# A change to a kernel

A Trainium2 kernel in raw Bass. Each change is traced through the code before it is run; then its result is given, and at the end why.

## The inputs

From the reference program:

~~~python
D_MODEL = 1024
BATCH = 1
SEQ = 512
DEPTH = 1
DEC_BATCH = 8
DEC_SEQ = 1
PAST_LEN = 2048
PAGE_SIZE = 128
MLA_HEADS = 16
Q_LORA = 384
KV_LORA = 256
NOPE_DIM = 64
ROPE_DIM = 32
V_DIM = 64
ROPE_THETA = 10000.0
Q_BLOCK = 128
SM_SCALE = 1.0 / math.sqrt(NOPE_DIM + ROPE_DIM)
SSM_EXPAND = 2
D_INNER = SSM_EXPAND * D_MODEL
SSM_HEAD_DIM = 64
SSM_HEADS = D_INNER // SSM_HEAD_DIM
SSM_GROUPS = 8
HEADS_PER_GROUP = SSM_HEADS // SSM_GROUPS
D_STATE = 128
CONV_W = 4
CONV_DIM = D_INNER + 2 * SSM_GROUPS * D_STATE
SSD_CHUNK = 128
D_FF = 4 * D_MODEL
EPS = 1e-6
IN_SPLITS = (Q_LORA, KV_LORA, ROPE_DIM, D_INNER, CONV_DIM, SSM_HEADS, D_MODEL, D_MODEL)
D_IN_PROJ = sum(IN_SPLITS)
kernel_name = "hybrid_mla_ssd_gated_decode_step"
~~~

The reference program's inputs, by name, type and shape:

~~~text
x_prompt: float32 [1, 512, 1024]
x_sample: float32 [8, 1, 1024]
cache_kv_latent: float32 [1, 160, 128, 256]
cache_k_rope: float32 [1, 160, 128, 32]
state_ssm: float32 [1, 8, 32, 64, 128]
state_conv: float32 [1, 8, 3, 4096]
page_table: int32 [8, 16]
w_in: float32 [1, 1024, 8896]
g_pre_mix: float32 [1, 1024]
g_q: float32 [1, 384]
w_uq: float32 [1, 384, 16, 96]
g_kv: float32 [1, 256]
w_uk: float32 [1, 256, 16, 64]
w_uv: float32 [1, 256, 16, 64]
w_conv: float32 [1, 4, 4096]
b_conv: float32 [1, 4096]
dt_bias: float32 [1, 32]
a_log: float32 [1, 32]
d_skip: float32 [1, 32]
g_ssm: float32 [1, 2048]
w_br_attn: float32 [1, 1024, 1024]
w_br_ssm: float32 [1, 2048, 1024]
w_out: float32 [1, 1024, 1024]
g_post_mix: float32 [1, 1024]
g_pre_mlp: float32 [1, 1024]
w_up: float32 [1, 1024, 4096]
w_down: float32 [1, 4096, 1024]
g_post_mlp: float32 [1, 1024]
~~~

## The kernel

This version passes the check below. Parts that the changes do not touch are left out, as marked.

~~~python
import numpy as np
import concourse.bass as bass
from concourse import mybir
from contextlib import ExitStack
F32 = mybir.dt.float32
F32R = mybir.dt.float32r
I32 = mybir.dt.int32
ALU = mybir.AluOpType
ACT = mybir.ActivationFunctionType
AX = mybir.AxisListType
P = 128
D_MODEL, SEQ, NB = 1024, 512, 8
T = SEQ + NB
HALF = T // 2
PAST, PAGE = 2048, 128
HEADS, Q_LORA, KV_LORA, NOPE, ROPE, V_DIM = 16, 384, 256, 64, 32, 64
D_INNER, SSM_HEADS, GROUPS, STATE, CONV_W = 2048, 32, 8, 128, 4
HPG = SSM_HEADS // GROUPS
CONV_DIM = D_INNER + 2 * GROUPS * STATE
# ... lines 20 to 25 left out
KT = D_MODEL // P
TOKT = 65
# ... lines 28 to 30 left out
RAWW = 3 + SEQ + 4 * NB
CONVW = RAWW - 3
SAMP0 = SEQ + 3
IN_LIN = ["x0", "x1", "b", "c", "z0", "z1"]
# ... lines 35 to 46 stand in the diff
PRE_LIN = ["bcx", "misc", "q0", "q1", "q2", "kv0", "kv1"]
PRE_CH = ["misc", "q0", "q1", "q2", "kv0", "kv1"]
ROW_GATES = [["gb0"], ["gb1"], ["gb2"], ["gb3"], ["gb4"], ["gb5"], ["gb6"], ["gb7"]]
GATES_BEFORE = [sum(len(names) for names in ROW_GATES[:b]) for b in range(NB + 1)]
LIN_C = len(PRE_LIN)
LIN_D = LIN_C + len(FIRST_LIN) + 7 * len(STEADY_LIN) + len(LAST_LIN)
# ... lines 53 to 65 left out
class Place:
    def __init__(self, index, slot, turn):
        self.index, self.slot, self.turn = index, slot, turn
    def next(self):
        return Place(self.index + 1, 1 - self.slot, self.turn + self.slot)
# ... lines 71 to 74 left out
def c_place(base, first, steady, last, i, name):
    if i == 0:
        return fixed(base + first.index(name))
    start = base + len(first)
    if i == GROUPS:
        return fixed(start + 7 * len(steady) + last.index(name))
    return fixed(start + (i - 1) * len(steady) + steady.index(name))
def row_lin(b, name):
# ... lines 83 to 89 stand in the diff
    return c_place(CH_C, FIRST_CH, STEADY_CH, LAST_CH, i, name)
class Chain:
    def __init__(self, eng, sem):
        self.eng, self.sem, self.base, self.local, self.i, self.per = eng, sem, 0, 0, 0, 0
    def link(self, ins):
        self.local += 1
        ins.then_inc(self.sem, 1)
        self.eng.wait_ge(self.sem, self.i * self.per + (self.base + self.local))
# ... lines 98 to 104 left out
SMALL = {}
ARENA = 18836
DMA_SCRATCH = 1024
SEMAPHORES = """w_loaded0 w_loaded1 w_split sa_quarter w_used w_hi_done dve_chain act_chain lin_done lin_free
# ... lines 109 to 115 stand in the diff
    bias_row top_row m_row m_col s_own s_mix p_tr p_row o_lat o_row o_sum o_done olat_hi_s olat_ready ov_hi ov_ready mg_val mg_hi mg_ready
    x_sum act_low acc_zero mix_sum x2_sum acc_sum mix_sq x_again n_stat n_diag x2_val x2_sq h_val h_hi h_ready relu_a f_hi f_ready acc_sq y_val y_out""".split()
def _lay_small():
    at = 0
    for name, n in (("gpre", 8), ("gq", 3), ("gkv", 2), ("gssm", 16), ("gpost", 8), ("gpremlp", 8),
                    ("gpostmlp", 8), ("dskip", 16), ("dtbias", 1), ("alog", 1), ("conv", 8 * 4 * 5)):
        SMALL[name] = (at, n)
        at += n
    return at
N_SMALL = _lay_small()
def build_layer(nc, d, o):
    ctx = ExitStack()
    with ctx:
        def sb(name, shape, dt=F32):
            return ctx.enter_context(nc.sbuf_tensor(name, shape, dt))
# ... lines 131 to 140 left out
        o_attn = sb("o_attn", [P, KT, SEQ])
# ... lines 142 to 146 left out
        ident = sb("ident", [P, P])
# ... lines 148 to 158 left out
        sdec_all = sb("sdec_all", [P, GROUPS, 2, 16])
        dtx = sb("dtx", [P, 2, NB])
# ... lines 161 to 168 left out
        st = sb("st", [P, 3, 8])
        diag_flat = sb("diag", [P, T])
        diag = diag_flat[:, :].rearrange("p (c t) -> p c t", c=8)
# ... lines 172 to 177 stand in the diff
        at = [0]
        def part(n, pat=None, **kw):
            v = arena[:, at[0]:at[0] + n]
            at[0] += n
            assert at[0] <= ARENA, at[0]
# ... lines 183 to 190 left out
        at[0] = 0
        raw = part(4 * RAWW, "p (k t) -> p k t", k=4)
        Kt = part(2 * T, "p (h t) -> p h t", h=2)
        xc = part(4 * CONVW, "p (k t) -> p k t", k=4)
        cacc_flat = part(4 * CONVW)
        cacc = cacc_flat.rearrange("p (k t) -> p k t", k=4)
        sC = cacc_flat[:, 0:NB * STATE].rearrange("p (b n) -> p b n", b=NB)
        assert 4 * CONVW >= NB * STATE + 2 * T
        early = at[0] - 2 * T
        sga_early = arena[:, early:at[0] + 2 * T].rearrange("p (k t) -> p k t", k=4)
# ... lines 201 to 207 stand in the diff
        rtmp = arena[:, at[0] + 16:at[0] + 16 + T]
        late = at[0] + 16
        Mt = part(512, "p (h l) -> p h l", h=HPG)
# ... lines 211 to 214 left out
        V = part(512, "p (c v) -> p c v", c=NCH)
        Pq = part(1024, "p (u s) -> p u s", u=2)
        PT = part(512)
        sS = part(2048, "p (t b n) -> p t b n", t=2, b=NB)
        Qt = part(2 * T, "p (h t) -> p h t", h=2)
        at[0] = 0
        kT = [arena[:, a:a + PAGES * KPAGE].rearrange("p (j c) -> p j c", j=PAGES) for a in (0, late)]
        at[0] = PAGES * KPAGE
        kr = o_attn[:, :, :].rearrange("p k t -> p (k t)").rearrange("p (j c) -> p j c", j=PAGES)
# ... lines 224 to 236 left out
        assert at[0] <= early
        assert late + PAGES * KPAGE <= ARENA - 2 * T
        at[0] = ARENA - 2 * T
        sga_late = part(2 * T, "p (k t) -> p k t", k=2)
        def sga_of(m):
            if m < 4:
                return sga_early[:, m, :]
            return sga_mid[:, m - 4, :] if m < EARLY else sga_late[:, m - EARLY, :]
        tg = diag_flat
        at[0] = 0
        x2 = part(KT * T, "p (k t) -> p k t", k=KT)
        etmp = arena[:, at[0]:at[0] + 2 * T].rearrange("p (k t) -> p k t", k=2)
        mix = part(KT * T, "p (k t) -> p k t", k=KT)
# ... lines 250 to 255 stand in the diff
        Pb = ctx.enter_context(nc.psum_tensor("Pb", [P, 4, 512], F32))
        def small_of(name, k=0):
            a, _ = SMALL[name]
            return small[:, bass.ds(k + a, 1)] if not isinstance(k, int) else small[:, a + k:a + k + 1]
        def lin_cols(pl, lo=0, hi=P):
            return lin[lo:hi, pl.slot, :, 0:HALF]
# ... lines 262 to 267 left out
        def spread(ap2, n):
            p_, a_ = ap2.shape
            return ap2.rearrange("p (a o) -> p a o", o=1).to_broadcast([p_, a_, n])
# ... lines 271 to 273 left out
        S = {n: sem(n) for n in SEMAPHORES}
        block = ctx.enter_context(nc.Block())
        @block.sync
        def _(sp):
# ... lines 278 to 314 left out
            sp.wait_ge(S["xc_ready"], 4 * GROUPS)
# ... lines 316 to 332 left out
            sp.wait_ge(S["st_out0"], 16 * GROUPS)
            sp.wait_ge(S["st_out1"], 16 * GROUPS)
# ... lines 335 to 353 left out
            sp.wait_ge(S["lin_free"], LIN_OV)
# ... lines 355 to 362 left out
        def _(pool):
# ... lines 364 to 383 left out
            for k in range(KT):
# ... lines 385 to 387 left out
                else:
                    pool.wait_ge(S["x2_sum"], k)
                    pool.tensor_tensor(sqsum[:, 0, :], sqsum[:, 0, :], sq2[:, k, :], ALU.add).then_inc(S["x2_sum"], 1)
# ... lines 391 to 393 left out
        def _(pe):
            def free_slot(pl):
                if not isinstance(pl.index, int) or pl.index >= 2:
                    pe.wait_ge(S["lin_free"], pl.index - 1)
# ... lines 398 to 400 left out
            def linear(pl, ch, offs, rhs, opens=True, between=None, rhs_ready=None, at_turn=None, low_ready=None):
                if opens:
                    pe.wait_ge(S["w_hi_done"], ch.index + 1)
                free_slot(pl)
                n = len(offs)
                def passes(k, of):
                    off, (rh, rl) = offs[k], rhs[k]
                    for w, r, p in of:
                        r = (rh, rl)[r]
                        for hf in range(2):
                            mm = pe.matmul(lin[:, pl.slot, hf, 0:HALF], w[:, ch.slot, off:off + P],
# ... lines 412 to 424 left out
                elif opens:
                    pe.wait_ge(S["w_split"], ch.index + 1)
                if between:
                    between()
                for k in range(n):
                    mm = passes(k, ((w_lo, 0, 2),))
                mm.then_inc(S["lin_done"], 1)
# ... lines 432 to 435 left out
            def statistics(out, src, n):
                for c in range(8):
                    for k in range(n):
                        mm = pe.matmul(out[:, c:c + 1], src[:, k, TOKT * c:TOKT * (c + 1)], ones[:, 0:1],
                                       start=(k == 0), stop=(k == n - 1))
                return mm
            def broadcast_stat(pl):
                free_slot(pl)
                for hf in range(2):
                    mm = pe.matmul(lin[:, pl.slot, hf, 0:HALF], ones[0:TOKT, :], diag[0:TOKT, 4 * hf:4 * hf + 4, :],
                                   start=True, stop=True)
                mm.then_inc(S["lin_done"], 1)
# ... lines 448 to 475 left out
            def group(i):
                has_in = not (isinstance(i, int) and i == GROUPS)
                has_rest = not (isinstance(i, int) and i == 0)
# ... lines 479 to 487 left out
                def value_rows():
                    ch, pl = c_chunk(i, "UKV"), c_lin(i, "uv")
                    free_slot(pl)
                    for c in range(NCH):
                        for k in range(2):
# ... lines 493 to 496 left out
                            for n, (x, w) in enumerate(((a, wh), (a, wl), (b, wh))):
                                mm = pe.matmul(lin[:, pl.slot, 0, c * P:(c + 1) * P], x, w,
                                               start=(k == 0 and n == 0), stop=(k == 1 and n == 2))
                    mm.then_inc(S["lin_done"], 1)
                def latent_queries():
                    ch, pl = c_chunk(i, "UKV"), c_lin(i, "ql")
                    free_slot(pl)
                    pe.wait_ge(S["lin_free"], c_lin(i, "uq1").index + 1)
                    for k in range(2):
                        out = lin[:, pl.slot, 0, 16 * k:16 * k + 16]
                        for n, (w, r) in enumerate(((w_hi, qbd_hi), (w_hi, qbd_lo), (w_lo, qbd_hi))):
                            mm = pe.matmul(out, w[:, ch.slot, 256 + k * P:384 + k * P], r[:, :],
                                           start=(n == 0), stop=(n == 2))
                    mm.then_inc(S["lin_done"], 1)
                if not has_rest:
# ... lines 512 to 524 left out
                    pe.matmul(Pb[:, 1, :], ones[0:32, :], diag_flat[0:32, 0:SSM_HEADS * 16], start=True, stop=True
                              ).then_inc(S["sdec_mm"], 1)
# ... lines 527 to 533 left out
                def scores(u):
# ... lines 535 to 539 left out
                    pe.matmul(Pb[:, pb, q * P:(q + 1) * P], ident_r[:, :], amask_r[:, :],
                              start=False, stop=True).then_inc(S["scores"], 1)
                def transposes(u):
                    q, pb = u % 4, u % 2
                    pe.wait_ge(S["prob_ready"], g * 8 + (u + 1))
# ... lines 545 to 547 left out
                def values(u):
                    h, q, pb = u // 4, u % 4, u % 2
                    pe.wait_ge(S["pt_ready"], g * 8 + (u + 1))
                    for j in range(q + 1):
                        mm = pe.matmul(Pb[64 * h:64 * h + 64, pb, 0:P], V[:, j, 64 * h:64 * h + 64],
                                       PT[:, j * P:(j + 1) * P], start=(j == 0), stop=(j == q))
                    mm.then_inc(S["pv_done"], 1)
                def scan_front(c):
# ... lines 556 to 562 left out
                    pe.matmul(lin[:, pl.slot, 1, 3 * P:4 * P], xc[:, 2, tok], xc[:, 3, tok],
                              start=True, stop=True).then_inc(S["lin_done"], 1)
                def scan_back(c):
                    pe.wait_ge(S["lin_free"], c_lin(i, f"sA{c}").index + 1)
# ... lines 567 to 575 left out
                def first_scores():
                    pe.wait_ge(S["q_ready"], g * 2 + 2)
                    pe.wait_ge(S["lin_free"], c_lin(i - 1, "uv").index + 1)
                    scores(0)
                if g == 0:
                    pe.wait_ge(S["rows_ready"], 1)
                    pe.wait_ge(S["sdec_ready"], 1)
# ... lines 583 to 608 stand in the diff
                    if c < NCH - 1:
                        scores(u + 2)
                    values(u + 1)
# ... lines 612 to 616 left out
                if has_in:
                    queries(0)
                def spread_root():
                    pe.wait_ge(S["g_diag"], g + 1)
                    for hf in range(2):
                        mm = pe.matmul(Pb[:, hf, 0:HALF], ones[0:TOKT, :], diag[0:TOKT, 4 * hf:4 * hf + 4, :],
                                       start=True, stop=True)
                    mm.then_inc(S["g_spread"], 1)
# ... lines 625 to 647 left out
            def row_scores(b):
# ... lines 649 to 654 left out
                pe.matmul(lin[0:1, pl.slot, 0, 0:32], snb[64:96, 2:3], qpb[64:96, 2, :], start=False, stop=True
                          ).then_inc(S["lin_done"], 1)
# ... lines 657 to 663 left out
                for q in range(4):
                    rows_q = slice(32 * q, 32 * q + 32)
                    for n in range(4):
                        mm = pe.matmul(Pb[32 * n:32 * n + 32, bank, :].rearrange("p (i t) -> p i t", i=4)[:, :, rows_q],
                                       qpb[:, q, :], kT[bank][:, 4 * n:4 * n + 4, 256:KPAGE],
                                       start=False, stop=(q == 3))
                mm.then_inc(S["sc_done"], 1)
# ... lines 671 to 682 left out
            def row_values(b):
# ... lines 684 to 687 left out
                for i in range(4):
                    for n in range(4):
                        mm = pe.matmul(Pb[32 * n:32 * n + 32, 3, 0:256], PTs[:, i, 32 * n:32 * n + 32],
                                       latent_rows[b % 2][4 * n + i], start=(i == 0), stop=(i == 3))
                mm.then_inc(S["o_lat"], 1)
            def row_merge(b):
                pe.wait_ge(S["lin_free"], row_lin(b, "SN").index + 1)
# ... lines 695 to 699 left out
                for k in range(2):
                    mm = pe.matmul(Pb[:, 3, 256 + 16 * k:272 + 16 * k], ol_sb[:, k * P:(k + 1) * P], mix_w,
                                   start=True, stop=True)
                mm.then_inc(S["o_sum"], 1)
# ... lines 704 to 717 left out
            for pr in range(8):
                ch = fixed(CH_OV + pr // 4)
                if pr % 4 == 0:
                    pe.wait_ge(S["w_split"], ch.index + 1)
                for k in range(2):
# ... lines 723 to 725 left out
                    for n, (w, r) in enumerate(((w_hi, view[0]), (w_hi, view[1]), (w_lo, view[0]))):
                        mm = pe.matmul(lin[:, pl.slot, 0, 16 * pr:16 * pr + 16], w[:, ch.slot, off:off + P], r,
# ... lines 728 to 730 left out
            mm.then_inc(S["lin_done"], 1)
# ... lines 732 to 771 left out
        def _(act):
            chain = Chain(act, S["act_chain"])
            def done(pl):
                act.wait_ge(S["lin_done"], pl.index + 1)
            def round_chunk(ch):
                act.wait_ge(S[f"w_loaded{ch.slot}"], ch.turn * 16 + 16)
                if not (isinstance(ch.index, int) and ch.index < 2):
                    act.wait_ge(S["w_used"], ch.index - 1)
                act.activation(w_hi[:, ch.slot, :], w_stage[:, ch.slot, :], ACT.Copy).then_inc(S["w_hi_done"], 1)
# ... lines 781 to 790 left out
            act.dma_start(raw[:, :, SAMP0:RAWW], d["hist"][0]).then_inc(S["hist_in"], 16)
# ... lines 792 to 821 left out
            def group(i):
                has_in = not (isinstance(i, int) and i == GROUPS)
                has_rest = not (isinstance(i, int) and i == 0)
                g = i - 1
                hist = d["hist"]
                def history():
                    act.wait_ge(S["xc_ready"], i * 4)
# ... lines 829 to 856 left out
                def conv_tanh(n):
                    k = n if has_rest else FIRST_CONV[n]
                    act.wait_ge(S["conv_acc"], i * 4 + (n + 1))
                    act.activation(xc[:, k, :], cacc[:, k, :], ACT.Tanh).then_inc(S["conv_tanh"], 1)
                def conv_rows_out():
                    act.wait_ge(S["lin_free"], c_lin(i, "c").index + 1)
                    act.dma_start(o["convT"][i], raw[:, :, SEQ:RAWW]).then_inc(S["conv_out"], 16)
                def state_in():
                    for t in range(2):
                        act.wait_ge(S[f"st_out{t}"], i * 16)
                        act.dma_start(sS[:, t], d["state"][:, i * 4 + 2 * t:i * 4 + 2 * t + 2, :, :].rearrange(
                            "b h p n -> (h p) b n")).then_inc(S[f"st_in{t}"], 16)
                def scaled_state(t):
                    act.wait_ge(S[f"st_in{t}"], i * 16 + 16)
                    for b in range(NB):
# ... lines 872 to 877 stand in the diff
                    act.activation(cols(Qt[0:64, h, :]), lin_cols(pl, 0, 64), ACT.Copy)
                    act.activation(qbd_hi[64 * h:64 * h + 64, 8 * h:8 * h + 8],
                                   lin[0:64, pl.slot, 1, HALF - NB:HALF], ACT.Copy).then_inc(S["qbd_hi_s"], 1)
                def keys_out():
                    pl = c_lin(i, "uk")
                    done(pl)
                    act.activation(cols(Kt[0:64, 0, :]), lin_cols(pl, 0, 64), ACT.Copy).then_inc(S["k_act"], 1)
                    pl = c_lin(i, "uv")
                    done(pl)
                    act.activation(V[:, :, :], lin[:, pl.slot, 0, :].rearrange("p (c v) -> p c v", c=NCH), ACT.Copy
                                   ).then_inc(S["v_act"], 1)
                if not has_rest:
# ... lines 890 to 911 left out
                    round_chunk(c_chunk(i, "z0").next())
# ... lines 913 to 915 left out
                    round_chunk(c_chunk(i, "z1").next())
# ... lines 917 to 919 left out
                    round_chunk(c_chunk(i, "UKV"))
                    queries_out(0)
                    queries_out(1)
                    round_chunk(c_chunk(i, "UKV").next())
                    keys_out()
                    act.wait_ge(S["sdec_ready"], 1)
                    scaled_state(0)
                    scaled_state(1)
# ... lines 928 to 933 stand in the diff
                    act.wait_ge(S["max_bias"], g * 8 + (u + 1))
                    act.activation(Pq[:, pb, 0:(q + 1) * P], Pb[:, pb, 0:(q + 1) * P], ACT.Exp,
                                   bias=sm[:, 2 + pb:3 + pb], scale=SM_SCALE, accum_out=sm[:, 4 + pb:5 + pb]
                                   ).then_inc(S["exp_done"], 1)
                if has_in:
                    history()
                else:
                    done(c_lin(GROUPS - 1, "ql"))
# ... lines 942 to 952 left out
                for c in range(NCH):
# ... lines 954 to 958 left out
                    act.activation(Brow[:, :], lin[:, pl.slot, 1, 256:384], ACT.Copy).then_inc(S["a_row"], 1)
# ... lines 960 to 984 left out
                    if c == 0:
                        for t in range(2):
                            act.wait_ge(S["st_new"], g * 2 + (t + 1))
                            act.dma_start(o["stateT"][:, g * 4 + 2 * t:g * 4 + 2 * t + 2, :, :].rearrange(
                                "b h p n -> (h p) b n"), sS[:, t]).then_inc(S[f"st_out{t}"], 16)
# ... lines 990 to 1005 left out
                else:
                    attention_rounded(NCH - 1)
                    act.wait_ge(S["pv_done"], 8 * GROUPS)
                    act.wait_ge(S["st_out0"], 16 * GROUPS)
                    act.wait_ge(S["st_out1"], 16 * GROUPS)
# ... lines 1011 to 1017 left out
                if has_in:
                    queries_out(1)
                rows_rounded(1)
                if has_in:
                    round_chunk(c_chunk(i, "SA"))
                    keys_out()
                else:
                    load_keys(1, 12, PAGES)
                    gate_evac(6)
                    round_chunk(c_chunk(i, "SA"))
                    gate_evac(7)
                round_chunk(c_chunk(i, "SB"))
# ... lines 1030 to 1037 stand in the diff
            group(GROUPS)
            act.drain().then_inc(S["groups_over"], 1)
            act.wait_ge(S["lin_done"], LIN_D)
            for k in OA_ORDER[6:]:
                act.activation(mid_hi[:, k, 0:SEQ], o_attn[:, k, :], ACT.Copy).then_inc(S["oa_hi"], 1)
            act.wait_ge(S["groups_over"], 3)
            def row(b, last):
# ... lines 1045 to 1051 left out
                act.activation(sms[:, 4:5], lin[:, row_lin(b, "SN").slot, 1, P:P + 1], ACT.Exp, bias=sms[:, 2:3],
# ... lines 1053 to 1099 left out
            def up(lin_at, ch_at, blk_slot):
                for j in range(4):
# ... lines 1102 to 1105 left out
                    act.wait_ge(S["lin_free"], pl.index + 1)
# ... lines 1107 to 1120 left out
            for k in range(KT):
                if k % 2 == 0 and k < 6:
                    round_chunk(fixed(ca + 9 + k // 2))
                act.wait_ge(S["lin_free"], LIN_H - KT + k + 1)
                act.activation(sq2[:, k, :], acc[:, k, :], ACT.Square).then_inc(S["acc_sq"], 1)
        @block.vector
        def _(dve):
            chain = Chain(dve, S["dve_chain"])
            link = chain.link
            def done(pl):
                dve.wait_ge(S["lin_done"], pl.index + 1)
# ... lines 1132 to 1142 left out
            def normed(n, src, gain, pl, val, hi_of, lo_of, s_val, s_hi, s_ready, base):
# ... lines 1144 to 1153 left out
                dve.nop().then_inc(S["lin_free"], 1)
# ... lines 1155 to 1162 left out
            dve.tensor_tensor(sq[:, 0, :], sq[:, 0, :], sq[:, 1, :], ALU.add).then_inc(S["x_sum"], 1)
# ... lines 1164 to 1185 left out
            dve.nop().then_inc(S["lin_free"], 1)
# ... lines 1187 to 1212 left out
            dve.tensor_copy(kpe_s[64:96, :], Kt[64:96, 0, SEQ:T]).then_inc(S["lin_free"], 1)
            for k in range(5):
                done(fixed(2 + k))
                dve.wait_ge(S["lat_sq"], k + 1)
                dve.tensor_copy(cols(lat[:, k, :]), lin_cols(fixed(2 + k))).then_inc(S["lin_free"], 1)
# ... lines 1218 to 1242 left out
            def group(i):
                has_in = not (isinstance(i, int) and i == GROUPS)
                has_rest = not (isinstance(i, int) and i == 0)
                g = i - 1
                def raw_samples(k):
                    if not has_in:
                        gate_free(k)
                    else:
# ... lines 1251 to 1255 left out
                        dve.tensor_copy(raw[:, k, SAMP0 + 3:RAWW:4], lin[:, pl.slot, 1, HALF - NB:HALF]
                                        ).then_inc(S["lin_free"], 1)
                def z_gate(k):
                    dve.wait_ge(S["z_tanh"], i * 2 + (k + 1))
                    pl = c_lin(i, f"z{k}")
                    dve.scalar_tensor_tensor(cols(sz_of(i, k)), cols(sz_of(i, k)), 1.0, lin_cols(pl),
                                             ALU.add, ALU.mult).then_inc(S["lin_free"], 1)
                def gate_free(k):
                    pl = c_lin(i, f"ga{k}")
                    dve.wait_ge(S["ga_tanh"], k + 1)
                    dve.wait_ge(S["lin_free"], pl.index)
                    dve.nop().then_inc(S["lin_free"], 1)
# ... lines 1268 to 1273 left out
                def conv(n, taps=(0, 1, 2, 3)):
# ... lines 1275 to 1278 left out
                    dve.wait_ge(S["lin_free"], c_lin(i, IN_LIN[k]).index + 1)
                    if has_rest:
                        dve.wait_ge(S["xc_ready"], i * 4)
                    for t in taps:
                        if t == 0:
                            link(dve.tensor_scalar(a, raw[:, k, 0:CONVW], tap(0), tap(4), ALU.mult, ALU.add))
                        elif t < 3:
                            link(dve.scalar_tensor_tensor(a, raw[:, k, t:t + CONVW], tap(t), a, ALU.mult, ALU.add))
                        else:
                            dve.scalar_tensor_tensor(a, raw[:, k, 3:3 + CONVW], tap(3), a, ALU.mult, ALU.add
                                                     ).then_inc(S["conv_acc"], 1)
                def silu(n):
                    k = n if has_rest else FIRST_CONV[n]
# ... lines 1292 to 1297 stand in the diff
                    link(dve.tensor_tensor(cols(Qt[64:128, h, :]), lin_cols(pl, 64, 128), cols(ropet[64:128, :]), ALU.mult))
                    dve.wait_ge(S["qbd_hi_s"], i * 2 + (h + 1))
                    dve.tensor_tensor(qbd_lo[64 * h:64 * h + 64, 8 * h:8 * h + 8],
                                      lin[0:64, pl.slot, 1, HALF - NB:HALF],
                                      qbd_hi[64 * h:64 * h + 64, 8 * h:8 * h + 8].bitcast(F32), ALU.subtract
                                      ).then_inc(S["lin_free"], 1)
                    link(dve.tensor_copy(rtmp[64:96, 0:NB], Qt[96:128, h, SEQ:T]))
                    dve.tensor_tensor(qpe_s[64:96, :, i * 2 + h], Qt[64:96, h, SEQ:T], rtmp[64:96, 0:NB], ALU.add
                                      ).then_inc(S["q_ready"], 1)
                def keys_out():
                    pl = c_lin(i, "uk")
                    done(pl)
                    dve.wait_ge(S["k_act"], i + 1)
                    dve.tensor_copy(cols(Kt[0:64, 1, :]), lin_cols(pl, 64, 128)).then_inc(S["lin_free"], 1)
                def value_rows_free():
                    dve.wait_ge(S["v_act"], i + 1)
                    dve.wait_ge(S["lin_free"], c_lin(i, "uv").index)
                    dve.nop().then_inc(S["lin_free"], 1)
                def latents_out():
# ... lines 1317 to 1321 left out
                    cp.then_inc(S["lin_free"], 1)
                if not has_rest:
# ... lines 1324 to 1343 left out
                    dve.wait_ge(S["sdec_mm"], 1)
                    for h in range(2):
                        src = Pb[64 * h:64 * h + 64, 1, :].rearrange("p (f t h c) -> p f t h c", f=GROUPS, t=2, h=2)
                        cp = dve.tensor_copy(sdec_all[64 * h:64 * h + 64, :, :, :], src[:, :, :, h, :])
                    cp.then_inc(S["sdec_ready"], 1)
                    dve.wait_ge(S["sdec_ready"], 1)
# ... lines 1350 to 1353 left out
                    value_rows_free()
                    conv(2)
                    latents_out()
# ... lines 1357 to 1362 stand in the diff
                    dve.wait_ge(S["scores"], g * 8 + (u + 1))
                    link(dve.reduce_max(sm[:, pb:pb + 1], Pb[:, pb, 0:(q + 1) * P], AX.X))
                    dve.tensor_scalar(sm[:, 2 + pb:3 + pb], sm[:, pb:pb + 1], -SM_SCALE, None, ALU.mult
                                      ).then_inc(S["max_bias"], 1)
                def normalise(u):
                    q, pb = u % 4, u % 2
                    dve.wait_ge(S["exp_done"], g * 8 + (u + 1))
                    link(dve.reciprocal(sm[:, 6 + pb:7 + pb], sm[:, 4 + pb:5 + pb]))
                    dve.tensor_scalar(Pq[:, pb, 0:(q + 1) * P], Pq[:, pb, 0:(q + 1) * P], sm[:, 6 + pb:7 + pb],
                                      None, ALU.mult).then_inc(S["prob_ready"], 1)
                def scan_front(c):
                    pl = c_lin(i, f"sA{c}")
                    done(pl)
                    tok = slice(CHUNK * c, CHUNK * (c + 1))
                    heads = bass.ds(g * 4, 4)
                    dve.tensor_tensor(seg[:, :, :], lin[:, pl.slot, 0, :].rearrange("p (h l) -> p h l", h=HPG),
# ... lines 1379 to 1389 left out
                    dve.tensor_tensor(Mt[:, :, :], repeat(lin[:, pl.slot, 1, 384:512], HPG), seg[:, :, :], ALU.mult
                                      ).then_inc(S["lin_free"], 1)
                def scan_back(c):
                    dve.wait_ge(S["y_done"], g * 4 + (c + 1))
                    for t in range(2):
                        y = dve.scalar_tensor_tensor(yT[:, t, CHUNK * c:CHUNK * (c + 1)],
                                                     xc[:, t, CHUNK * c:CHUNK * (c + 1)], small_of("dskip", g * 2 + t),
                                                     Pb[:, 3, P * t:P * (t + 1)], ALU.mult, ALU.add)
# ... lines 1398 to 1401 left out
                    link(dve.tensor_tensor(state[:, :].rearrange("p (h d) -> p h d", h=HPG),
                                           state[:, :].rearrange("p (h d) -> p h d", h=HPG),
                                           ecs[:, :, CHUNK - 1:CHUNK].to_broadcast([P, HPG, 64]), ALU.mult))
# ... lines 1405 to 1408 left out
                    dve.tensor_tensor(state[:, :], state[:, :], Pb[:, 3, 256:512], ALU.add
                                      ).then_inc(S["state_ready"], 1)
                    dve.wait_ge(S["state_ready"], g * 4 + (c + 1))
# ... lines 1412 to 1441 stand in the diff
                for c in range(NCH):
                    u = 2 * c
                    normalise(u)
                    row_max(u + 1)
                    scan_front(c)
                    normalise(u + 1)
# ... lines 1448 to 1453 stand in the diff
                    if has_in and c in (1, 2):
                        conv(c - 1)
                    if has_in and c == NCH - 1:
# ... lines 1457 to 1462 left out
                    if not has_in and c == 1:
                        queries(0)
                if has_in:
# ... lines 1466 to 1500 left out
                for m in range(8):
                    pl = c_lin(i, f"s{m}")
                    done(pl)
                    dve.tensor_tensor(cols(acc[:, m, :]), cols(acc[:, m, :]), lin_cols(pl), ALU.add
                                      ).then_inc(S["lin_free"], 1)
# ... lines 1506 to 1527 left out
            def row(b):
# ... lines 1529 to 1547 left out
                dve.tensor_scalar(sum_w, own_head, sms[:, 4:5], sms[:, 3:4], ALU.mult, ALU.mult
                                  ).then_inc(S["lin_free"], 1)
# ... lines 1550 to 1552 left out
                def ssm_gate():
                    dve.wait_ge(S["gb_tanh"], b + 1)
                    dve.scalar_tensor_tensor(at_g(acc, b), tg[:, :], 1.0, at_g(acc, b), ALU.add, ALU.mult
                                             ).then_inc(S["lin_free"], 1)
                dve.wait_ge(S["lin_free"], row_lin(b, "SN").index + 1)
                if len(ROW_GATES[b]) > 1:
                    dve.wait_ge(S["ga_tanh"], int(ROW_GATES[b][0][2:]) + 1)
                    dve.nop().then_inc(S["lin_free"], 1)
# ... lines 1561 to 1580 left out
            dve.nop().then_inc(S["lin_free"], 1)
            for i in range(0, KT // 2):
                for j in range(2):
# ... lines 1584 to 1586 left out
                    dve.scalar_tensor_tensor(cols(etmp[:, j, :]), cols(sga_of(m)), 1.0, lin_cols(pl),
                                             ALU.add, ALU.mult).then_inc(S["lin_free"], 1)
                    dve.wait_ge(S["lin_free"], pl.index + 1)
                    dve.tensor_tensor(etmp[:, j, :], etmp[:, j, :], at_g(acc, m), ALU.add).then_inc(S["mg_val"], 1)
# ... lines 1591 to 1595 left out
            for i in range(0, KT // 2):
                for j in range(2):
                    pl = looped(LIN_F, 2, i, j)
                    dve.wait_ge(S["mix_sq"], i * 2 + (j + 1))
                    dve.tensor_copy(cols(at_g(mix, i * 2 + j)), lin_cols(pl)).then_inc(S["lin_free"], 1)
# ... lines 1601 to 1608 left out
            for k in range(KT):
                link(dve.scalar_tensor_tensor(cols(mix[:, k, :]), cols(mix[:, k, :]), small_of("gpost", k),
                                              lin_cols(pl), ALU.mult, ALU.mult))
                dve.tensor_tensor(x2[:, k, :], x2[:, k, :], mix[:, k, :], ALU.add).then_inc(S["x2_val"], 1)
            dve.nop().then_inc(S["lin_free"], 1)
# ... lines 1614 to 1617 left out
            def up(lin_at, blk_slot, blk):
                for j in range(4):
                    pl = lin_at(j)
                    dve.wait_ge(S["relu_a"], blk * 4 + (j + 1))
                    dve.tensor_tensor(cols(relu[:, j % 2, :]), lin_cols(pl), cols(relu[:, j % 2, :]), ALU.mult
                                      ).then_inc(S["lin_free"], 1)
# ... lines 1624 to 1635 left out
            def down(lin_at, last=False):
                for m in range(8):
                    pl = lin_at(m)
                    done(pl)
                    dve.tensor_tensor(cols(acc[:, m, :]), cols(acc[:, m, :]), lin_cols(pl), ALU.add
                                      ).then_inc(S["lin_free"], 1)
# ... lines 1642 to 1659 left out
            for k in range(KT):
                link(dve.scalar_tensor_tensor(cols(mix[:, k, :]), cols(acc[:, k, :]), small_of("gpostmlp", k),
                                              lin_cols(pl), ALU.mult, ALU.mult))
                dve.tensor_tensor(mix[:, k, :], mix[:, k, :], x2[:, k, :], ALU.add).then_inc(S["y_val"], 1)
# ... lines 1664 to 1668 left out
def weight_stream(w_in, w_uq, w_uk, w_uv, w_br_attn, w_br_ssm, w_out, w_up, w_down):
# ... lines 1670 to 1673 left out
    def put(*parts):
        at = 0
# ... lines 1676 to 1695 left out
    def group_rest(name, g):
# ... lines 1697 to 1700 left out
        elif name == "UKV":
            uk = w_uk[:, 2 * g:2 * g + 2, :].reshape(KV_LORA, P)
            uv = w_uv[:, 2 * g:2 * g + 2, :].reshape(KV_LORA, P)
# ... lines 1704 to 1737 left out
def lay_out(x):
# ... lines 1739 to 1752 left out
    for name, (at, n) in SMALL.items():
# ... lines 1754 to 1757 left out
    at, n = SMALL["conv"]
# ... lines 1759 to 1785 left out
def give_back(r, chan):
# ... lines 1787 to 1792 left out
    ssm = r["ssmT"].reshape(GROUPS, STATE, HPG, 64).transpose(0, 2, 3, 1).reshape(SSM_HEADS, 64, STATE)
    out = (y[:SEQ][None], y[SEQ:][:, None], kv[:SEQ][None, None], pe[:SEQ][None, None], ssm[None, None],
           conv[:, 0:3].T[None, None], kv[SEQ:][None, :, None], pe[SEQ:][None, :, None], r["stateT"][None],
           rows.transpose(1, 2, 0)[None])
    return tuple(np.ascontiguousarray(x) for x in out)
def build(nc, arrays):
# ... lines 1799 to 1804 stand in the diff
    from concourse.bass_utils import run_bass_kernel_spmd
    arrays, chan = lay_out(inputs)
    nc = bacc.Bacc("TRN2", target_bir_lowering=False, num_devices=1, dynamic_dma_scratch_size=DMA_SCRATCH)
# ... lines 1808 to 1810 left out
~~~

## The check

Each version is built for the chip and then run in the instruction-level simulator with its race detector on. The run must end, and the outputs must be finite and agree with the reference within bounds. A version can fail by a data race, a semaphore race, a deadlock, NaN or inf, wrong values, a read of memory that it has not written, or a refusal by the build. The simulator fills memory that was never written with NaN and refuses most reads of bytes that still belong to an earlier tile. The race detector takes semaphore waits and drains, with what follows from them, as order. Queue order serves between TensorE's matmuls and transposes, except in the row-tile case below; on another engine it does not order a compute instruction's write after an earlier compute instruction's read, whatever the distance. It also counts as data races, when nothing orders them, two engines on one PSUM bank and 32-partition quadrant, reads included; two matmuls from different row tiles of one tiling mode into one bank and quadrant; and two Pool instructions in which different Q7 cores both read or both write the same 16 partitions, the cores being counted from each operand's start partition. A wait on an engine's compute instruction covers its earlier compute instructions. Most reads of SBUF or PSUM bytes last written under another tensor's name are refused, padding included.

## Change 1, to the kernel above

~~~diff
--- before.py
+++ after.py
@@ -35,12 +35,12 @@
 S_LIN = [f"s{m}" for m in range(8)]
 FIRST_LIN = ["x0", "x1", "bcq", "b", "c", "bckv", "z0", "z1", "uq0", "uq1", "uk", "uv", "ql"]
 FIRST_CONV = [3, 0, 1, 2]
-STEADY_LIN = (["bB", "x0", "sA0", "x1", "bC", "sA1", "b", "sA2", "c", "sA3", "z0", "z1", "uq0", "uq1", "uk", "uv", "ql"]
+STEADY_LIN = (["x0", "sA0", "x1", "sA1", "b", "sA2", "c", "sA3", "z0", "z1", "uq0", "uq1", "uk", "uv", "ql"]
               + S_LIN)
 EARLY = 6
 OA_ORDER = [0, 1, 2, 3, 4, 7, 5, 6]
 OA_BEFORE = [0, 2, 4, 5, 6]
-LAST_LIN = (["bB", "ga0", "sA0", "ga1", "bC", "sA1", "ga2", "sA2", "ga3", "sA3", "ga4", "ga5", "ga6", "ga7"] + S_LIN)
+LAST_LIN = (["ga0", "sA0", "ga1", "sA1", "ga2", "sA2", "ga3", "sA3", "ga4", "ga5", "ga6", "ga7"] + S_LIN)
 FIRST_CH = IN_LIN + ["UQ", "UKV"]
 STEADY_CH = IN_LIN + ["UQ", "UKV", "SA", "SB"]
 LAST_CH = [f"ga{k}" for k in range(KT)] + ["SA", "SB"]
@@ -83,7 +83,7 @@
     return fixed(LIN_D + b + GATES_BEFORE[b] + (["SN"] + ROW_GATES[b]).index(name))
 def row_chunk(b, q):
     return fixed(CH_D + GATES_BEFORE[b] + q)
-C_LIN = [FIRST_LIN, ["x0", "bB"] + STEADY_LIN[2:]] + [STEADY_LIN] * 6 + [LAST_LIN]
+C_LIN = [FIRST_LIN] + [STEADY_LIN] * 7 + [LAST_LIN]
 def c_lin(i, name):
     return fixed(LIN_C + sum(len(order) for order in C_LIN[:i]) + C_LIN[i].index(name))
 def c_chunk(i, name):
@@ -109,7 +109,7 @@
     sdec_rhs x_in0 x_in1 x_in2 x_in3 consts_in ones_set pe_gate sp_gate act_gate exp_alog sq_x stat_done rstd_diag norm_val norm_hi act_ready
     dt_raw kpe_ready lat_sq sp_ln cs_ready cs_hi cs_low sel_sum cs_split rows_tr rows_ready kv_val kv_out kpe_out arena_free
     hist_in conv_out raw_act conv_acc conv_tanh xc_ready qbd_hi_s q_ready k_act v_act
-    sdec_mm sdec_ready st_in0 st_in1 st_scaled st_new st_out0 st_out1 scores max_bias exp_done prob_ready
+    sdec_mm sdec_ready st_in0 st_in1 st_scaled smp_ready smp_out b_in c_in st_new st_out0 st_out1 scores max_bias exp_done prob_ready
     pt_done pt_ready pv_done o_ready a_row a_seg a_ecs a_exp y_done state_ready state_out
     yg_ready sqg_ready g_stat g_diag g_spread g_val g_hi g_ready z_tanh groups_over
     oa_hi oa_ready pg_k0 pg_k1 pg_r0 pg_r1 qb_ready sc_done s_bias s_exp  ga_tanh gb_tanh
@@ -172,6 +172,7 @@
         snb = sb("snb", [P, 3])
         sga_mid = sb("sga_mid", [P, 2, T])
         sm = sb("sm", [P, 8])
+        smp = sb("smp", [P, 2, NB])
         sms = sb("sms", [P, 8])
         ahead = sb("ahead", [SSM_HEADS, 1])
         arena = sb("arena", [P, ARENA])
@@ -201,7 +202,7 @@
         sz = part(4 * T, "p (k t) -> p k t", k=4)
         yT = part(2 * T, "p (k t) -> p k t", k=2)
         state = part(256)
-        sT = arena[:, at[0]:at[0] + 2048].rearrange("p (t b n) -> p t b n", t=2, b=NB)
+        sT = arena[:, at[0]:at[0] + 1024].rearrange("p (b n) -> p b n", b=NB)
         sqg = arena[:, at[0]:at[0] + 2 * T].rearrange("p (k t) -> p k t", k=2)
         seg = part(512, "p (h l) -> p h l", h=HPG)
         ecs = part(512, "p (h l) -> p h l", h=HPG)
@@ -250,6 +251,11 @@
         sq2 = part(KT * T, "p (k t) -> p k t", k=KT)
         relu = part(2 * T + 68)[:, 68:].rearrange("p (k t) -> p k t", k=2)
         sqsum = part(T, "p (k t) -> p k t", k=1)
+        sT_first = o_attn[:, 6:8, :].rearrange("p k t -> p (k t)").rearrange("p (b n) -> p b n", b=NB)
+        B_all = sga_mid[:, :, :].rearrange("p k t -> p (k t)")[:, 0:NB * STATE]
+        def C_all(g):
+            a = early + 2 * T if g == GROUPS - 1 else early + 2 * T - 4 * CONVW + NB * STATE
+            return arena[:, a:a + NB * STATE]
         def sz_of(i, k):
             return sz[:, 2 * (i % 2) + k, :]
         lin = ctx.enter_context(nc.psum_tensor("lin", [P, 2, 2, 512], F32))
@@ -583,26 +589,15 @@
                     pe.wait_ge(S["cs_split"], 1)
                     first_scores()
                     project(0)
-                pe.wait_ge(S["xc_ready"], g * 4 + 4)
-                def on_all(name, k):
-                    pl = c_lin(i, name)
-                    free_slot(pl)
-                    for b in range(NB):
-                        mm = pe.matmul(lin[:, pl.slot, b // 4, (b % 4) * P:(b % 4 + 1) * P],
-                                       xc[:, k, SAMP0 + 4 * b:SAMP0 + 4 * b + 1].to_broadcast([P, P]), ident[:, :],
-                                       start=True, stop=True)
-                    mm.then_inc(S["lin_done"], 1)
-                on_all("bB", 2)
                 if g:
                     first_scores()
                     project(0)
+                pe.wait_ge(S["xc_ready"], g * 4 + 4)
                 for c in range(NCH):
                     u = 2 * c
                     scan_front(c)
                     scores(u + 1)
                     project(c + 1, between=lambda: transposes(u))
-                    if c == 0:
-                        on_all("bC", 3)
                     values(u)
                     transposes(u + 1)
                     scan_back(c)
@@ -872,6 +867,17 @@
                         scaled = act.activation(sS[:, t, b, :], sS[:, t, b, :], ACT.Identity,
                                                 scale=sdec_all[:, i, t, 8 + b:9 + b])
                     scaled.then_inc(S["st_scaled"], 1)
+                def samples_out(t):
+                    act.wait_ge(S["smp_ready"], i * 2 + t + 1)
+                    act.dma_start(o["samples"][i, t], smp[:, t, :]).then_inc(S["smp_out"], 16)
+                def samples_in(t):
+                    act.wait_ge(S["smp_out"], i * 32 + 16 * (t + 1))
+                    if t == 0:
+                        act.wait_ge(S["st_new"], i * 2)
+                    else:
+                        act.wait_ge(S["xc_ready"], i * 4 + 4)
+                    act.dma_start((B_all, C_all(i))[t], o["samples"][i, t].rearrange("n b -> (n b)").partition_broadcast(P)
+                                  ).then_inc(S[("b_in", "c_in")[t]], 16)
                 def queries_out(h):
                     pl = c_lin(i, f"uq{h}")
                     done(pl)
@@ -928,6 +934,10 @@
                     conv_tanh(2)
                     conv_tanh(3)
                     act.wait_ge(S["rows_ready"], 1)
+                    for t in range(2):
+                        samples_out(t)
+                    for t in range(2):
+                        samples_in(t)
                     return
                 def exponent(u):
                     q, pb = u % 4, u % 2
@@ -1030,8 +1040,13 @@
                 if has_in:
                     conv_tanh(3)
                     scaled_state(0)
+                round_chunk(c_chunk(i, "SB").next())
+                if has_in:
+                    samples_out(0)
                     scaled_state(1)
-                round_chunk(c_chunk(i, "SB").next())
+                    samples_in(0)
+                    samples_out(1)
+                    samples_in(1)
             group(0)
             for i in range(1, GROUPS):
                 group(i)
@@ -1292,6 +1307,13 @@
                     dve.wait_ge(S["conv_tanh"], i * 4 + (n + 1))
                     dve.scalar_tensor_tensor(xc[:, k, :], xc[:, k, :], 1.0, cacc[:, k, :], ALU.add, ALU.mult
                                              ).then_inc(S["xc_ready"], 1)
+                    if has_rest and k >= 2:
+                        samples_apart(k - 2)
+                def samples_apart(t):
+                    if t == 0:
+                        dve.wait_ge(S["smp_out"], i * 32)
+                    dve.wait_ge(S["xc_ready"], i * 4 + (3 + t if has_rest else 4))
+                    dve.tensor_copy(smp[:, t, :], xc[:, 2 + t, SAMP0:CONVW:4]).then_inc(S["smp_ready"], 1)
                 def queries_out(h):
                     pl = c_lin(i, f"uq{h}")
                     done(pl)
@@ -1357,6 +1379,8 @@
                     conv(3)
                     silu(2)
                     silu(3)
+                    samples_apart(0)
+                    samples_apart(1)
                     return
                 def row_max(u):
                     q, pb = u % 4, u % 2
@@ -1412,30 +1436,24 @@
                 if g == 0:
                     row_max(0)
                     raw_samples(0)
-                dve.wait_ge(S["xc_ready"], g * 4 + 4)
-                dve.wait_ge(S["st_scaled"], g * 2 + 2)
-                link(dve.tensor_tensor(dtx[:, :, :], sdec_all[:, g, :, 0:8], xc[:, 0:2, SAMP0:CONVW:4], ALU.mult))
-                pl = c_lin(i, "bB")
-                bB = lin[:, pl.slot, :, :].rearrange("p a (b n) -> p (a b) n", b=4)
-                done(pl)
-                link(dve.tensor_tensor(sT[:, 0], bB, spread(dtx[:, 0, :], STATE), ALU.mult))
-                dve.tensor_tensor(sT[:, 1], bB, spread(dtx[:, 1, :], STATE), ALU.mult).then_inc(S["lin_free"], 1)
-                dve.wait_ge(S["lin_free"], pl.index + 1)
-                for t in range(2):
-                    dve.tensor_tensor(sS[:, t], sS[:, t], sT[:, t], ALU.add).then_inc(S["st_new"], 1)
-                    dve.wait_ge(S["st_new"], g * 2 + (t + 1))
+                def sample_states():
+                    dve.wait_ge(S["xc_ready"], g * 4 + 4)
+                    dve.wait_ge(S["st_scaled"], g * 2 + 2)
+                    link(dve.tensor_tensor(dtx[:, :, :], sdec_all[:, g, :, 0:8], xc[:, 0:2, SAMP0:CONVW:4], ALU.mult))
+                    dve.wait_ge(S["b_in"], g * 16 + 16)
+                    for t in range(2):
+                        new = sT if g else sT_first
+                        link(dve.tensor_tensor(new, B_all.rearrange("p (n b) -> p b n", b=NB), spread(dtx[:, t, :], STATE),
+                                               ALU.mult))
+                        dve.tensor_tensor(sS[:, t], sS[:, t], new, ALU.add).then_inc(S["st_new"], 1)
+                        dve.wait_ge(S["st_new"], g * 2 + (t + 1))
                 if g:
+                    sample_states()
                     raw_samples(0)
                     row_max(0)
                 def sample_y(t):
-                    pl = c_lin(i, "bC")
-                    if t == 0:
-                        dve.wait_ge(S["xc_ready"], i * 4)
-                        done(pl)
-                    bC = lin[:, pl.slot, :, :].rearrange("p a (b n) -> p (a b) n", b=4)
-                    link(dve.tensor_tensor(sC[:, :, :], bC, sS[:, t], ALU.mult))
-                    if t == 1:
-                        dve.nop().then_inc(S["lin_free"], 1)
+                    dve.wait_ge(S["c_in"], g * 16 + 16)
+                    link(dve.tensor_tensor(sC[:, :, :], C_all(g).rearrange("p (n b) -> p b n", b=NB), sS[:, t], ALU.mult))
                     link(dve.reduce_sum(ysum[:, :], sC[:, :, :], AX.X))
                     dve.scalar_tensor_tensor(yT[:, t, SEQ:T], xc[:, t, SAMP0:CONVW:4], small_of("dskip", g * 2 + t),
                                              ysum[:, :], ALU.mult, ALU.add)
@@ -1448,6 +1466,8 @@
                     if c < NCH - 1:
                         raw_samples(c + 1)
                     if c == 0:
+                        if g == 0:
+                            sample_states()
                         sample_y(0)
                     if not has_in and c:
                         attention_low(c - 1)
@@ -1799,6 +1819,7 @@
     d = {n: nc.dram_tensor("in_" + n, arrays[n].shape, mybir.dt.from_np(arrays[n].dtype), kind="ExternalInput").ap()
          for n in INS}
     o = {n: nc.dram_tensor("out_" + n, tuple(shape), F32, kind="ExternalOutput").ap() for n, shape in OUTS.items()}
+    o["samples"] = nc.dram_tensor("samples", (GROUPS, 2, P, NB), F32, kind="Internal").ap()
     build_layer(nc, d, o)
 def kernel(**inputs):
     import concourse.bacc as bacc
~~~

### Trace

1. Hunks in order:
- Linear lists: `bB`, `bC` removed; `LAST_LIN` starts with `ga0`; `C_LIN` is uniform.
- Semaphores: `smp_ready smp_out b_in c_in` added.
- SBUF: `smp` [128,2,8] added.
- `sT`: 1024 columns over `seg`/`ecs`, was 2048.
- Views: `sT_first` (o_attn 6:8), `B_all` (sga_mid), `C_all(g)` (arena).
- PE: `on_all` removed; the `xc_ready` wait follows `first_scores`/`project(0)`.
- Activation: `samples_out`, `samples_in` defined; called at the end of group 0 and of the steady groups; `round_chunk(SB.next)` moved ahead of `scaled_state(1)`.
- Vector: `samples_apart` added; `sample_states` replaces the inline code, at c=0 for g=0; `sample_y` reads `C_all`.
- DRAM: internal `samples` (8,2,128,8).

2. Linear counts. STEADY is now 15+8=23, FIRST 13, LAST 12+8=20. `LIN_D` and `c_lin` both come from list lengths: LIN_C=7, x0 of group 1 is at 20, sA0 at 21, x0 of group 2 at 43. PE issues `project(0)`, `scan_front(0)`, `project(1)`, `scan_front(1)`, matching x0, sA0, x1, sA1. The last group runs ga0, sA0, ga1, sA1. The removed `lin_done`/`lin_free` pairs went together: two PE increments, and on Vector one on the second sT multiply and one on the `nop`. The numbering agrees.

3. Does the moved PE wait lose its cover? `scan_front` reads xc and comes after `pe.wait_ge(S["xc_ready"], g * 4 + 4)`. `first_scores` has its own q_ready and lin_free waits. It holds.

4. Sample columns: `SAMP0:CONVW:4` is 515:544:4, eight columns 515..543, the same ones as `SAMP0 + 4 * b`. `smp[:, t, :]` is [128,8] and the DRAM slice is [128,8], flattened to n*8+b and broadcast to [128,1024]. `"p (n b) -> p b n"` with b=8 gives [128,8,128], the shape of `sS[:, t]`. Values are right if the data has landed.

5. Reuse of smp. In group 1, `samples_apart(0)` waits `smp_out` >= 32, which is the full total of group 0's two stores. In group 7 it waits for 224. Both prior stores are then complete, so the copies over smp are ordered. `smp_ready` goes 2i+1, 2i+2 by Vector copies, and Activation waits for `i * 2 + t + 1`. The copy for t=1 follows `xc_ready` 4i+4. These close.

6. Steady Activation tail, i=1: `samples_out(0)` after smp_ready 3; then `samples_in(0)` waits smp_out >= 48. Only store 0 of this group is in flight, since group 0's 32 is reached (Vector's wait for 32 precedes smp_ready 3). Then `samples_out(1)`, and `samples_in(1)` waits for 64. Each value has one meaning.

7. Group 0 Activation tail is written differently:
`for t in range(2): samples_out(t)` and then `for t in range(2): samples_in(t)`.
Run by hand: wait smp_ready>=1, store 0 with smp_out += 16; wait smp_ready>=2, store 1 with smp_out += 16; then `act.wait_ge(S["smp_out"], i * 32 + 16 * (t + 1))` with i=0, t=0 is smp_out >= 16. No wait on smp_out stands between the two stores. Can store 1 meet this wait? smp_ready>=2 orders only the Vector copies, not completion of store 0. Both are HWDGE DMAs from Activation. The Trainium skill (DMA: Bandwidth & Descriptors) says completion is not FIFO per issuing engine, and that two DMAs in flight on one semaphore can fill an intermediate count between them. So 16 may be made of store 1's increments, or of a mix. The load of `samples[0, 0]` can then start before store 0 has landed. The second load waits for 32 and is sound. The other wait in `samples_in(0)`, `st_new` >= 0, adds nothing.

8. Does any printed line order store 0 before that load otherwise? Vector's wait in group 0 is smp_out >= 0, so it is empty. smp_ready comes from Vector. Issue on one queue is no completion order. Nothing closes it. The consequence is a wait that different increments can meet, and behind it an unordered DRAM write and read of `samples[0, 0]`.

9. B_all in sga_mid. The next load waits `st_new` >= 2i, so both Vector updates of group i-1 are over. Group 7's copy is read in group(8); Activation there waits st_new for the state store at c=0, and gates 4 and 5 come later in LAST_LIN. It closes.

10. C_all for g<7 starts 1024 columns into cacc (4*544=2176), ending at 2048, beside sC at 0..1024. The load waits xc_ready 4i+4, so tanh and silu no longer need cacc. The next conv overwrites it from c=1; where `sample_y(1)` is called is left out, so that neighbour cannot be fully closed.

11. C_all(7) is at early+2T, the start of sz, columns 0..1023, slots 0 and 1. Group 7's own gates are in slots 2 and 3. Are group 6's reads finished? `round_chunk(c_chunk(i, "SB").next())` now precedes the load and waits for w_used through chunk SA, whose matmuls presumably consume the gated y; their lines are left out. Gate 2's later write over the same bytes waits for lin_done of ga2, whose `between` transposes(2) wait for prob_ready from Vector's normalise at c=1, after `sample_y(0)`. Plausible.

12. sT over seg/ecs for g>0 is used before `scan_front(0)`. For g=0 the call comes after `scan_front(0)`, and `sT_first` in o_attn 6:8 avoids seg and ecs (2*512=1024 columns). The product is linked before the add reads it, and the next t follows the st_new wait.

13. Deadlock for g=0: `sample_states` needs xc_ready 4, st_scaled 2, b_in 16, all from the tail of Activation's group 0. That tail needs Vector's `samples_apart`, issued before its return. No cycle appears. The earlier `round_chunk` waits on PE, whose group work needs none of the tail that was moved behind it.

14. Weighing: the only break on printed lines is step 7. It exists in every build, since the race detector judges order and not the timing of one run. The semaphore ambiguity is met at Activation's wait, before the DRAM read that it should protect, so a semaphore race ranks above a data race. The unseen gaps of steps 10 and 11 are weaker. The forecast is a semaphore race on `smp_out` in group 0.

Verdict before the run: it fails with a semaphore race (chance of passing: 9 in 100).

### Result

The version failed with a semaphore race.

~~~text
SemaphoreRace: Activation (I-14487) waits for semaphore $158 smp_out >= 16, which can be met by Activation (I-14483) (incremented it to 16) and also by Activation (I-14485) (incremented it to 32): on hardware the wait may pass after either.
~~~

## Trying a fix

Step 7 found it: `smp_out >= 16` (I-14487) is `samples_in(0)` in group 0; I-14483 and I-14485, reaching 16 and 32, are the stores of `samples_out(0)` and `samples_out(1)`. Store 1 must be issued after that wait, as the steady tail already does.

~~~diff
--- before.py
+++ after.py
@@ -937,5 +937,4 @@
                     for t in range(2):
                         samples_out(t)
-                    for t in range(2):
                         samples_in(t)
                     return
~~~

Store 1 now follows the wait for 16, so only store 0 can meet it, and 32 is the full total for the second load. No new cycle arises, since the wait needs only store 0. The groups from 1 on already interleave. What remains is a second fault hidden so far: the reuse of `cacc` or `sz` by `C_all`, or of `sga_mid` by `B_all`, which rests partly on left-out lines. Chance of passing: 80 in 100.

The patched version passed the check.

The run confirms that issuing store 1 after the wait for 16 closes the race; the patched version was not run on a chip. The patch cures the fault at its only place. "Store 1 must be issued after that wait" is stricter than the rule: ordering store 1 after the completion of store 0, giving each store its own semaphore, or making the first load wait for 32 would also serve. It gives up the overlap in group 0 of store 1 with store 0. "What remains is a second fault hidden so far" was a guess resting partly on left-out lines; the check met no such fault.

## Why change 1 failed

The deciding rule is on the DMA page of the Trainium skill: completion is not FIFO per issuing engine, so while two DMAs on one semaphore are in flight, an intermediate value does not tell which of them has landed. Before the change `on_all` brought these samples over through PSUM, ordered by `lin_done` and `lin_free`, with no DRAM round trip.

A chip could be harmed by this: the load into `B_all` may read `samples[0, 0]` before it has landed. Stale values on a chip were not run.

The trace in hindsight. The forecast was right. Step 7 decided it; step 8 found nothing else that orders the store before the load, and step 6 rightly cleared the steady order. One step is wrong in a detail: step 13 says that xc_ready 4 comes from the tail of Activation's group 0, but Vector's `silu` increments `xc_ready`, after the `conv_tanh` of Activation that it waits for. The absence of a cycle is not affected. Step 10 left the next conv against `sample_y(1)` open because lines are left out, and step 11 leaned on "presumably" for the matmuls behind `w_used` and placed only `sample_y(0)` before gate 2's write, though `sample_y(1)` reads `C_all(7)` too. The patched version keeps those views and passes, which settles both doubts for the check only, not for a chip. The unordered DRAM access of step 8 is the same fault's consequence, and the patched version no longer has it.

To carry over. When a change makes several DMAs share one completion semaphore, check the prologue separately from the steady loop: a wait for an intermediate multiple of 16 is sound only if every later DMA on that semaphore is ordered after the wait, or after the completion of the DMAs that the wait counts.
